# A change to a kernel

A Trainium2 kernel in Tile. Each change is traced through the code before it is run; then its result is given, and at the end why.

## The inputs

From the reference program:

~~~python
D_MODEL = 2048
BATCH = 1
SEQ = 512
DEPTH = 1
CHUNK = 64
N_META = 16
SSM_WIDTH = D_MODEL // 2
SSM_GROUP = 16
SSM_GROUPS = SSM_WIDTH // SSM_GROUP
SSM_STATE = 64
SB_WIDTH = D_MODEL // 2
SB_HEADS = 8
SB_HEAD_DIM = SB_WIDTH // SB_HEADS
Q_BLOCK = 128
IN_WIDTH = 2 * SSM_WIDTH + 4 * SB_WIDTH
DEEPNORM_ALPHA = (2.0 * DEPTH) ** 0.25
DEEPNORM_BETA = (8.0 * DEPTH) ** -0.25
LN_EPS = 1e-5
DT_MIN = 1e-3
DT_MAX = 1e-1
kernel_name = "hybrid_s5_stickbreaking_gated_deepnorm"
~~~

The reference program's inputs, by name, type and shape:

~~~text
x: float32 [1, 512, 2048]
meta_tokens: float32 [16, 2048]
w_in: float32 [1, 2048, 6144]
ssm_lambda_re: float32 [1, 64, 64]
ssm_lambda_im: float32 [1, 64, 64]
ssm_log_dt: float32 [1, 64]
ssm_b_re: float32 [1, 64, 64, 16]
ssm_b_im: float32 [1, 64, 64, 16]
ssm_c_re: float32 [1, 64, 16, 64]
ssm_c_im: float32 [1, 64, 16, 64]
ssm_d: float32 [1, 64, 16]
w_glu: float32 [1, 1024, 2048]
b_glu: float32 [1, 2048]
w_branch_ssm: float32 [1, 1024, 2048]
w_branch_sb: float32 [1, 1024, 2048]
w_gate: float32 [1, 2048, 4096]
b_gate: float32 [1, 4096]
w_out: float32 [1, 2048, 2048]
ln_gain: float32 [1, 2048]
ln_bias: float32 [1, 2048]
~~~

## The kernel

This version passes the check below. Parts that the changes do not touch are left out, as marked.

~~~python
from contextlib import ExitStack
import concourse.bass as bass
import concourse.tile as tile
from concourse import mybir
from concourse._compat import with_exitstack
F32 = mybir.dt.float32
F32R = mybir.dt.float32r
BF16 = mybir.dt.bfloat16
I32 = mybir.dt.int32
ACTF = mybir.ActivationFunctionType
ALU = mybir.AluOpType
PSUM = bass.MemoryType.PSUM
DRAM = bass.MemoryType.DRAM
P = 128
D = 2048
KT = D // P
T = 8
NK = 66
MK = 2
L = T * NK
S = 512
SK = S // T
NM = T * MK
HALF = ((0, 256), (256, L))
LP = 576
NT = 8
NG = 8
HOLD = 7
ALPHA = 2.0 ** 0.25
EPS = 1e-5
RMAGIC = 12582912.0
# ... lines 32 to 52 left out
):
    nc = tc.nc
    V, A, PE, SP, G = nc.vector, nc.scalar, nc.tensor, nc.sync, nc.gpsimd
    def pool(name, bufs=1, space=None, side=None):
        kw = dict(name=name, bufs=bufs)
        if space is not None:
            kw["space"] = space
        else:
            kw["reuse_waits"] = "tile"
            if side is not None:
                kw["side"] = side
        st = ExitStack()
        p = st.enter_context(tc.tile_pool(**kw))
        return p, st
    dram = ctx.enter_context(tc.tile_pool(name="dram", bufs=1, space=DRAM))
    acc_p = ctx.enter_context(tc.tile_pool(name="acc", bufs=4, space=PSUM))
    aux_p = ctx.enter_context(tc.tile_pool(name="aux", bufs=2, space=PSUM))
    aux2_p = ctx.enter_context(tc.tile_pool(name="aux2", bufs=1, space=PSUM))
    const = ctx.enter_context(tc.tile_pool(name="const", bufs=1))
    top = ctx.enter_context(tc.tile_pool(name="top", bufs=1, side="right"))
    top.tile([P, 24], F32, name="toppad")
    raw_p = ctx.enter_context(tc.tile_pool(name="raw", bufs=3))
    hi_p = ctx.enter_context(tc.tile_pool(name="hi", bufs=3))
    lo_p = ctx.enter_context(tc.tile_pool(name="lo", bufs=3))
    NCH = wst.shape[0]
# ... lines 78 to 83 left out
    def tt(out, a, b, op, eng=V):
        eng.tensor_tensor(out, a, b, op)
    def split_lo(lo, src, hi):
        tt(lo, src, hi.bitcast(F32), ALU.subtract)
    def aux(two=False):
        if two:
            return aux2_p.tile([P, 1024], F32, name="aux2")
        return aux_p.tile([P, 512], F32, name="aux")
# ... lines 92 to 94 left out
    held = {}
    GATES = 96
    NSEV = KT
    NFAC = NCH + 3 * NSEV
# ... lines 99 to 101 left out
    def load_raw(c, p_=None, tag="raw", **kw):
        t = (p_ or raw_p).tile([P, 1024], F32, tag=tag, name="raw", **kw)
        SP.dma_start(out=t, in_=wst[use[c]])
        return t
    def load_upto(f):
        while issued[0] <= min(f, NFAC - 1):
            i = issued[0]
            pr = pair_of(i)
            if pr is None:
                raws[i] = load_raw(chunk_of(i))
            else:
                n_, x = pr
                c = GATES + 4 * n_
                w = sev.setdefault(n_, {})
                nx = sev.setdefault(n_ + 1, {})
                if i == GATES:
                    load_first(w, c)
                    load_second(w, c)
                if x == 1:
                    w["12"] = load_raw(c + 1)
                elif x == 5 and n_ < NSEV - 1:
                    load_first(nx, c + 4)
                elif x == 6 and n_ < NSEV - 1:
                    load_second(nx, c + 4)
            issued[0] += 1
    def load_first(w, c):
        w["11"] = load_raw(c)
        w["22"] = load_raw(c + 3, sev["p"], "r22", bufs=2)
    def load_second(w, c):
        w["21"] = load_raw(c + 2)
    summed = [GATES]
    def sums_upto(f):
        while summed[0] <= min(f, GATES + 7 * NSEV - 1):
            n_, x = pair_of(summed[0])
            w = sev[n_]
            if x == 0:
                w["s1"] = sev["p"].tile([P, 1024], F32, tag="s1", name="s1")
                tt(w["s1"], w["21"], w["22"], ALU.add)
            elif x == 1:
                w["s2"] = sev["p"].tile([P, 1024], F32, tag="s2", name="s2")
                tt(w["s2"], w["s1"], w["11"], ALU.subtract)
            elif x == 2:
                tt(w["21"], w["11"], w["21"], ALU.subtract)
            elif x == 4:
                tt(w["s2"], w["12"], w["s2"], ALU.subtract)
            summed[0] += 1
    FACTOR = ("11", "s2", "s1", "21", "12", "s2", "22")
    def prep_upto(f):
        while prepped[0] <= min(f, NFAC - 1):
            i = prepped[0]
            pr = pair_of(i)
            t = raws.pop(i) if pr is None else sev[pr[0]][FACTOR[pr[1]]]
            hp, lp = held.get(i, (hi_p, lo_p))
            h = hp.tile([P, 1024], F32R, tag="hi", name="whi")
            lo = lp.tile([P, 1024], F32R, tag="lo", name="wlo")
            A.copy(h, t)
            if GATES - 1 <= i + 1:
                sums_upto(i + 1)
            split_lo(lo, t, h)
            his[i], los[i] = h, lo
            prepped[0] += 1
    def mm3(o, ah, al, bh, bl, start, stop, **kw):
        PE.matmul(o, ah, bh, start=start, stop=False, **kw)
        PE.matmul(o, ah, bl, start=False, stop=False, **kw)
        PE.matmul(o, al, bh, start=False, stop=stop, **kw)
    jk = lambda ap, n: ap.rearrange("p (j k) -> p j k", k=n)
    nat = lambda ap: ap.rearrange("p (k j) -> p j k", j=T)
    ud = [dram.tile([P, L], F32, name=f"ud{i}") for i in range(NT)]
    zd = [dram.tile([P, S], F32, name=f"zd{i}") for i in range(NT)]
    gd = [dram.tile([P, S], F32, name=f"gd{i}") for i in range(NT)]
    od = [dram.tile([P, S], F32, name=f"od{i}") for i in range(NT)]
    gtd = [dram.tile([P, S], F32, name=f"gtd{i}") for i in range(2 * KT)]
    sd = [dram.tile([16, NG * 240], F32, name=f"sd{i}") for i in range(NT)]
    pvd = [dram.tile([T, 64, 64], F32, name=f"pvd{r}") for r in range(2)]
# ... lines 176 to 179 left out
    def run_fillers():
        while fillers and fillers[0][0] <= piece[0]:
            fillers.pop(0)[1]()
    def schedule(items):
        fillers.extend((piece[0] + p_, f) for p_, f in items)
        fillers.sort(key=lambda t: t[0])
    def slot(pieces, finish=None, chunks=1, ahead=2, soon=False):
        c = ctr[0]
        while pend and soon:
            pend.pop(0)()
        prep_upto(c + chunks - 1 + ahead)
        while pend:
            pend.pop(0)()
        h = [his.pop(c + x) for x in range(chunks)]
        lo = [los.pop(c + x) for x in range(chunks)]
        if chunks == 1:
            h, lo = h[0], lo[0]
        for k, f in enumerate(pieces):
            if k == 5 and ahead:
                load_upto(c + chunks - 1 + ahead + 3)
            run_fillers()
            f(h, lo)
            piece[0] += 1
        ctr[0] += chunks
        if finish is not None:
            pend.append(finish)
    with tc.manual_schedule():
        xp, x_st = pool("x", side="left")
        Xh = xp.tile([P, KT, LP], F32R, name="Xh")
        Xl = xp.tile([P, KT, LP], F32R, name="Xl")
        cp, c_st = pool("ssmc", side="right")
        ma, ma_st = pool("mainA", side="right")
        tp, t_st = pool("tmp", side="right")
        lr = tp.tile([P, P], F32, name="lr")
        li = tp.tile([P, P], F32, name="li")
        dt = tp.tile([P, P], F32, name="dt")
        xts = {}
        def load_x(c, n):
            xt = tp.tile([P, 2, L], F32, tag="xt", bufs=4, name="xt")
            SP.dma_start(out=xt[:, 0:n, :], in_=xT[:, c:c + n, :])
            xts[c] = xt[:, 0:n, :], n
            for e in range(1, n):
                xts[c + e] = xt[:, e:e + 1, :], 0
        def split_x(c):
            x, n = xts[c]
            r = x[:, 0, :].rearrange("p (j k) -> p j k", k=NK)[:, :, MK:NK]
            h, lo = jk(Xh[:, c, 0:S], SK), jk(Xl[:, c, 0:S], SK)
            A.copy(h, r)
            if n:
                m = x.rearrange("p c (j k) -> p c j k", k=NK)[:, :, :, 0:MK]
                mh_, ml_ = (t[:, c:c + n, S:L].rearrange("p c (j k) -> p c j k", k=MK) for t in (Xh, Xl))
                A.copy(mh_, m)
            split_lo(lo, r, h)
            if n:
                split_lo(ml_, m, mh_)
        held[3] = (tp, tp)
        first, last_ = slice(0, 256), slice(256, 1024)
        def load_part(c, cs_):
            if c not in raws:
                raws[c] = raw_p.tile([P, 1024], F32, tag="raw", name="raw")
            SP.dma_start(out=raws[c][:, cs_], in_=wst[c][:, cs_])
        def prep_part(c, cs_):
            if c not in his:
                his[c] = hi_p.tile([P, 1024], F32R, tag="hi", name="whi")
                los[c] = lo_p.tile([P, 1024], F32R, tag="lo", name="wlo")
            A.copy(his[c][:, cs_], raws[c][:, cs_])
            split_lo(los[c][:, cs_], raws[c][:, cs_], his[c][:, cs_])
        wz = tp.tile([P, 256], F32R, name="wz")
        V.memset(wz.bitcast(F32), 0.0)
        wo_ = aux()
        for _ in range(14):
            PE.matmul(wo_[:, 0:256], wz[:, 0:P], wz, start=True, stop=True)
        load_x(0, 1)
        load_part(0, first)
        load_part(1, first)
        load_x(1, 1)
        load_part(0, last_)
        load_part(1, last_)
        load_x(2, 2)
        load_x(4, 2)
        for t_, src in ((dt, ldt), (lr, lam[0]), (li, lam[1])):
            SP.dma_start(out=t_, in_=src)
        load_x(6, 2)
        split_x(0)
        prep_part(0, first)
        prep_part(1, first)
        split_x(1)
        prep_part(0, last_)
        prep_part(1, last_)
        issued[0] = prepped[0] = 2
        ident = const.tile([P, P], F32, name="ident")
        sgn2 = const.tile([P, 2], F32, name="sgn2")
        sgn, nsgn = sgn2[:, 0:1], sgn2[:, 1:2]
        bg = const.tile([P, 16], F32, name="bg")
        bga = const.tile([P, 32], F32, name="bga")
        masku = const.tile([P, P], F32, name="masku")
        maskl = const.tile([P, P], F32, name="maskl")
        def load_const():
            SP.dma_start(out=ident, in_=cid)
            SP.dma_start(out=sgn2, in_=csgn)
            SP.dma_start(out=bg, in_=bglu)
            SP.dma_start(out=bga, in_=bgate)
            SP.dma_start(out=masku, in_=cmask)
        one = const.tile([P, 1], F32, name="one")
        G.memset(one, 1.0)
        nt_ = [0]
        def tmp(e, tag="g"):
            nt_[0] += 1
            return tp.tile([P, P], F32, tag="ds" + tag, bufs=11 if tag == "v" else 6, name=f"ds{nt_[0]}")
        def ts(o, a, s1, s2, op0, op1, e=V):
            e.tensor_scalar(o, a, s1, s2, op0, op1)
        def stt(o, a, s, b, op0, op1, e=V):
            if e is V:
                e.scalar_tensor_tensor(o, a, s, b, op0, op1)
            else:
                t = tp.tile([P, P], F32, tag="sttg", bufs=2, name="sttg")
                e.tensor_single_scalar(t, a, s, op0)
                tt(o, t, b, op1, e)
        def vexp(o, x0, e, tag):
            x = tmp(e, tag)
            ts(x, x0, -200.0, 100.0, ALU.max, ALU.min, e)
            yield
            n = tmp(e, tag)
# ... lines 303 to 317 left out
            n1 = tmp(e, tag)
            ts(n1, n, -126.0, 127.0, ALU.max, ALU.min, e)
            yield
            n2 = tmp(e, tag)
            tt(n2, n, n1, ALU.subtract, e)
            yield
            ts(n2, n2, -126.0, 127.0, ALU.max, ALU.min, e)
            yield
            s1 = tp.tile([P, P], I32, tag="ib", bufs=4, name="s1")
            ts(s1, n1, 127.0, 8388608.0, ALU.add, ALU.mult, e)
            yield
            s2 = tp.tile([P, P], I32, tag="ib", bufs=4, name="s2")
            ts(s2, n2, 127.0, 8388608.0, ALU.add, ALU.mult, e)
            yield
            stt(q, q, 1.0, s1.bitcast(F32), ALU.add, ALU.mult, e)
            yield
            tt(o, q, s2.bitcast(F32), ALU.mult, e)
            yield
        def vsincos(so, co, th, e, tag):
# ... lines 337 to 406 left out
            tt(so, so, t1, ALU.add, e)
            yield
            tt(t2, be, s, ALU.mult, e)
            yield
            tt(co, co, t2, ALU.subtract, e)
            yield
        cmt = {}
        def cmul(orr, oi, ar, ai, br, bi, shape, e):
            f = 1
            for s_ in shape[1:]:
                f *= s_
            dims = " ".join("abcd"[: len(shape) - 1])
            kw = {d: s_ for d, s_ in zip("abcd", shape[1:])}
            if e not in cmt:
                if e is G:
                    cmt[e] = [hs[:, 256 * (k % 2):256 * (k % 2 + 1)] for k in range(4)]
                else:
                    t = [tp.tile([P, 2, L], F32, tag="xt", bufs=4, name=f"cmv{k}") for k in range(2)]
                    cmt[e] = [t[k // 2][:, k % 2, :] for k in range(4)]
            tl = [t[:shape[0], :f].rearrange(f"p ({dims}) -> p {dims}", **kw) for t in cmt[e]]
            tt(tl[0], ar, br, ALU.mult, e)
            tt(tl[1], ai, bi, ALU.mult, e)
            yield
            tt(orr, tl[0], tl[1], ALU.subtract, e)
            tt(tl[2], ar, bi, ALU.mult, e)
            tt(tl[3], ai, br, ALU.mult, e)
            yield
            tt(oi, tl[2], tl[3], ALU.add, e)
            yield
        def power_table(tr, ti, n, w, e):
            m = 1
            while m < n:
                c = min(m, n - m)
                yield from cmul(
                    tr[:, m + 1:m + 1 + c, :], ti[:, m + 1:m + 1 + c, :],
                    tr[:, 1:1 + c, :], ti[:, 1:1 + c, :],
                    tr[:, m:m + 1, :].to_broadcast([P, c, w]),
                    ti[:, m:m + 1, :].to_broadcast([P, c, w]),
                    [P, c, w], e,
                )
                m += c
        mag = tp.tile([P, P], F32, name="mag")
        sn = tp.tile([P, P], F32, name="sn")
        cs = tp.tile([P, P], F32, name="cs")
        th = tp.tile([P, P], F32, name="th")
        be1 = cp.tile([P, T, 64], F32, name="be1")
        be2 = cp.tile([P, T, 64], F32, name="be2")
        frc = cp.tile([P, 64, 2], F32, name="frc")
        fic = cp.tile([P, 64, 2], F32, name="fic")
        mg8 = cp.tile([P, 64], F32, name="mg8")
        ebr = cp.tile([P, T, 64], F32, name="ebr")
        ebi = cp.tile([P, T, 64], F32, name="ebi")
        ear = cp.tile([P, 9, 64], F32, name="ear")
        eai = cp.tile([P, 9, 64], F32, name="eai")
        d0 = cp.tile([P, NG, NK], F32, name="d0")
        ut = cp.tile([P, NG * NK + 64], F32, name="ut")
        hs = cp.tile([P, NG * NK + 64], F32, name="hs")
        zer = tp.tile([16, 112], F32, name="zer")
        def params_a():
            yield from vexp(dt, dt, V, "m")
            tt(mag, lr, dt, ALU.mult)
            tt(th, li, dt, ALU.mult)
            yield
        def params_v():
            gens = [vsincos(sn, cs, th, V, "v"), vexp(mag, mag, V, "m")]
            while gens:
                for g in list(gens):
                    try:
                        next(g)
                    except StopIteration:
                        gens.remove(g)
                yield
        def params_g():
            tt(mg8, mag[:, 0:64], mag[:, 0:64], ALU.mult, G)
            tt(mg8, mg8, mg8, ALU.mult, G)
            tt(mg8, mg8, mg8, ALU.mult, G)
            yield from params_e()
        def params_w():
            pwr = tp.tile([P, T + 1, P], F32, name="pwr")
            pwi = tp.tile([P, T + 1, P], F32, name="pwi")
# ... lines 487 to 492 left out
            fr = tp.tile([P, P], F32, name="fr")
            fi = tp.tile([P, P], F32, name="fi")
# ... lines 495 to 504 left out
            tt(e2, nr, li, ALU.mult)
            yield
            tt(fr, fr, e1, ALU.add)
            tt(fi, fi, e2, ALU.subtract)
            tt(fr, fr, rden, ALU.mult)
            tt(fi, fi, rden, ALU.mult)
            yield
            yield from power_table(pwr, pwi, T, P, V)
            A.activation(be1, pwr[:, 0:T, 0:64], ACTF.Copy, scale=sgn)
            A.activation(be2, pwi[:, 0:T, 0:64], ACTF.Copy, scale=-1.0)
            A.copy(frc[:, :, 0], fr[:, 0:64])
            A.activation(fic[:, :, 0], fi[:, 0:64], ACTF.Copy, scale=nsgn)
            yield
            f4 = tmp(V, "m")[:, 0:64]
            yield from cmul(frc[:, :, 1], f4, fr[:, 0:64], fi[:, 0:64], pwr[:, 4, 0:64], pwi[:, 4, 0:64], [P, 64], V)
            A.activation(fic[:, :, 1], f4, ACTF.Copy, scale=nsgn)
            yield
            pvt = tp.tile([P, 2, L], F32, tag="xt", bufs=4, name="pvt")
            pvr, pvi = (pvt[0:64, k, 0:512].rearrange("p (a b) -> p a b", b=64) for k in range(2))
            yield from cmul(
                pvr, pvi, pwr[0:64, 1:T + 1, 64:128], pwi[0:64, 1:T + 1, 64:128],
                fr[0:64, None, 64:128].to_broadcast([64, T, 64]),
                fi[0:64, None, 64:128].to_broadcast([64, T, 64]),
                [64, T, 64], V,
            )
            pvt_.extend(((pvr, pvd[0]), (pvi, pvd[1])))
            yield
        def params_e():
            u0r, u0i = tmp(G)[:, 0:64], tmp(G)[:, 0:64]
            G.tensor_copy(u0r, cs[:, 0:64])
            ts(u0i, sn[:, 0:64], sgn, 0.0, ALU.mult, ALU.add, G)
            for step in range(6):
                if step == 3:
                    G.tensor_copy(ebr[:, 1, :], u0r)
                    G.tensor_copy(ebi[:, 1, :], u0i)
# ... lines 540 to 546 left out
        def drain(g):
            for _ in g:
                pass
# ... lines 550 to 555 left out
        def steps(g, at, end, n):
            def one_(g=g):
                next(g, None)
            return [(at + ((end - at) * k) // n, one_) for k in range(n)] + [(end, lambda: drain(g))]
        gv_, gw_ = params_v(), params_w()
        pvt_ = []
        def store_pv():
            for src, dst in pvt_:
                SP.dma_start(out=dst.rearrange("j g p -> g j p"), in_=src)
# ... lines 565 to 576 left out
        def open_main():
            nonlocal mp
            t_st.close()
            mp, st = pool("mainB", side="right")
            at = []
            for nm in ("h", "l"):
                at.append(mp.tile([P, 5, 256], F32R, name=f"at{nm}"))
            return st, at
        def tb(nm, shape, dt_=F32, bufs=1):
            return mp.tile(shape, dt_, tag=nm, bufs=bufs, name=nm)
        def ta(nm, shape, dt_=F32, bufs=1):
            return ma.tile(shape, dt_, tag=nm, bufs=bufs, name=nm)
        tiles = [{} for _ in range(NT)]
        def ssm_load(i):
            gs = slice(NG * i, NG * (i + 1))
            W = tiles[i]
            def f1():
                pp = tb("X1", [P, 2, NG, 64])
                W["pr"], W["pi"] = pp[:, 0], pp[:, 1]
                for r in range(2):
                    SP.dma_start(
                        out=pp[:, r].rearrange("p g q -> p (g q)"),
                        in_=bass.AP(pvd[r].tensor, pvd[r].offset + NG * 64 * i, [[4096, T], [0, 16], [1, NG * 64]]),
                    )
            def f2():
                bb_ = tb("X2", [P, 2, NG, 64])
                W["br"], W["bi"] = bb_[:, 0], bb_[:, 1]
                W["dd"] = tb("dd", [32, NG, 16])
                SP.dma_start(out=W["dd"], in_=dsk[:, gs, :])
                SP.dma_start(out=bb_, in_=brep[:, :, gs, :])
                cb = tb("cb", [P, 4, NG, 16])
                SP.dma_start(out=cb, in_=cbst[:, :, gs, :])
                for k, nm in enumerate(("c1", "c2", "b1", "b2")):
                    W[nm] = cb[:, k]
# ... lines 611 to 626 left out
        def ssm_stages(i):
            gs = slice(NG * i, NG * (i + 1))
            W = tiles[i]
            def s0():
                SP.dma_start(
                    out=ut[:, 0:NG * NK],
                    in_=bass.AP(ud[i].tensor, ud[i].offset, [[NK, T], [L, P], [1, NK]]),
                )
            def s1():
                vt = W["vt"] = tb("vt", [P, NG, 2, 64])
                t1, t2 = tb("tA", [P, NG, 64]), tb("tB", [P, NG, 64])
                tt(t1, W["pr"], W["br"], ALU.mult)
                tt(t2, W["pi"], W["bi"], ALU.mult)
                tt(vt[:, :, 0, :], t1, t2, ALU.subtract)
                t3, t4 = tb("tA", [P, NG, 64]), tb("tB", [P, NG, 64])
                tt(t3, W["pr"], W["bi"], ALU.mult)
                tt(t4, W["pi"], W["br"], ALU.mult)
                tt(vt[:, :, 1, :], t3, t4, ALU.add)
            def s1b():
                bb = W["bb"] = tb("bb", [P, NG, 2, 16])
                t5 = tb("tA", [P, NG, 2, 16])
                sh = [P, NG, 2, 16]
                tt(bb, W["b1"][:, :, None, :].to_broadcast(sh), frc[:, gs, :, None].to_broadcast(sh), ALU.mult)
                tt(t5, W["b2"][:, :, None, :].to_broadcast(sh), fic[:, gs, :, None].to_broadcast(sh), ALU.mult)
                tt(bb, bb, t5, ALU.add)
                dd = W["dd"]
                tt(dd, dd, ident[0:32, None, 0:16].to_broadcast([32, NG, 16]), ALU.mult)
            def s2(k):
                def f():
                    if k == 0:
                        W["ot"] = tb("ot", [P, NG, T, 16])
                        W["o2"] = tb("X1", [P, NG, T, 16])
                    if k < 2:
                        o, c, b = ((W["ot"], "c1", be1), (W["o2"], "c2", be2))[k]
                        tt(
                            o,
                            W[c][:, :, None, :].to_broadcast([P, NG, T, 16]),
                            b[:, :, gs].rearrange("p t g -> p g t")[:, :, :, None].to_broadcast([P, NG, T, 16]),
                            ALU.mult,
                        )
                    else:
                        tt(W["ot"], W["ot"], W["o2"], ALU.add)
                return f
            def s3():
                r = aux(True)
                rv = r[0:32, 0:512].rearrange("p (g t) -> p g t", t=64)
                for g in range(NG):
                    PE.matmul(
                        rv[:, g, :], W["bb"][:, g].rearrange("p v c -> p (v c)"),
                        W["ot"][:, g, 0:4].rearrange("p t c -> p (t c)"),
                        start=True, stop=True,
                    )
                W["rv"] = rv
            def s3b():
                rv = W["rv"]
                sev = tb("X1", [32, NG, 64])
                A.copy(sev[:, :, 16:64], rv[:, :, 16:64])
                tt(sev[:, :, 0:16], rv[:, :, 0:16], W["dd"], ALU.add)
                A.dma_start(
                    out=bass.AP(sd[i].tensor, sd[i].offset + 112, [[64, 2], [240, 16 * NG], [1, 64]]),
                    in_=sev.rearrange("p g t -> p (g t)"),
                )
            def s4():
                W["mt"] = tb("X2", [P, NG, P])
                SP.dma_start(
                    out=W["mt"],
                    in_=bass.AP(sd[i].tensor, sd[i].offset,
                                [[16, T], [NG * 240, 16], [240, NG], [1, P]]),
                )
                A.copy(d0[:, :, 1:NK], mg8[:, gs, None].to_broadcast([P, NG, NK - 1]))
            def s5():
                vp = aux(True).rearrange("p (g t) -> p g t", t=P)
                for g in range(NG):
                    PE.matmul(
                        vp[:, g, 0:NK], W["vt"][:, g].rearrange("p r q -> p (r q)"),
                        ut[:, g * NK:g * NK + NK], start=True, stop=True,
                    )
                W["vp"] = vp
            def s5a():
                vp = W["vp"]
                ec, es = W["ec"][:, :, 0:NK], W["es"][:, :, 0:NK]
                w1, w2 = tb("tA", [P, NG, NK]), tb("tB", [P, NG, NK])
                tt(w1, vp[:, :, 0:NK], ec, ALU.mult)
                tt(w2[0:64], vp[64:128, :, 0:NK], es[0:64], ALU.mult)
                tt(w2[64:128], vp[0:64, :, 0:NK], es[64:128], ALU.mult)
                W["w"] = (w1, w2)
            def s5b():
                w1, w2 = W["w"]
                tt(w1, w1, w2, ALU.add)
                zz = W["zz"] = tb("zz", [P, NG, NK])
                fl = lambda t: t.rearrange("p g k -> p (g k)")
                V.tensor_tensor_scan(fl(zz), fl(d0), fl(w1), 0.0, ALU.mult, ALU.add)
            def s5c():
                ec, es, zz = W["ec"][:, :, 0:NK], W["es"][:, :, 0:NK], W["zz"]
                hv = hs[:, 0:NG * NK].rearrange("p (g k) -> p g k", k=NK)
                h2 = tb("tB", [P, NG, NK])
                tt(h2[0:64], zz[64:128], es[0:64], ALU.mult)
                tt(h2[64:128], zz[0:64], es[64:128], ALU.mult)
                h1 = tb("tA", [P, NG, NK])
                tt(h1, zz, ec, ALU.mult)
                tt(hv, h1, h2, ALU.subtract)
            def s7():
                yp = aux(True).rearrange("p (g t) -> p g t", t=P)
                for g in range(NG):
                    PE.matmul(
                        yp[:, g, 0:SK], W["ot"][:, g].rearrange("p t c -> p (t c)"),
                        hs[:, g * NK + MK - 1:g * NK + MK - 1 + SK], start=True, stop=False,
                    )
                    PE.matmul(
                        yp[:, g, 0:SK], W["mt"][:, g, :],
                        ut[:, g * NK + MK:g * NK + MK + SK], start=False, stop=True,
                    )
                W["yp"] = yp
            def s7b():
                y = W["y"] = tb("zz", [P, NG, SK])
                A.copy(y, W["yp"][:, :, 0:SK])
            def s8():
                y = W["y"]
                t1 = tb("tA", [P, NG, SK])
                tt(t1, y, y, ALU.mult)
                V.tensor_scalar(t1, t1, 0.044715, 1.0, ALU.mult, ALU.add)
                tt(t1, t1, y, ALU.mult)
                sg = W["sg"] = tb("tB", [P, NG, SK])
                A.activation(sg, t1, ACTF.Sigmoid, scale=1.5957691216057308)
            def s9():
                z = tb("tA", [P, NG, SK])
                tt(z, W["y"], W["sg"], ALU.mult)
                A.dma_start(
                    out=bass.AP(zd[i].tensor, zd[i].offset, [[SK, T], [S, P], [1, SK]]),
                    in_=z.rearrange("p g k -> p (g k)"),
                )
            a = [(13, s1), (16, s1b), (20, s2(0)), (24, s2(1)), (26, s2(2)), (38, s3), (40, s3b), (46, s4)]
            if i == 0:
                a = [(24, s1), (27, s1b), (29, s2(0)), (31, s2(1)), (33, s2(2)), (47, s3), (49, s3b), (55, s4)]
            y = 3 if i == 0 else 0
            return [(0, s0)] + a + [
                (50 + y, s5), (52 + y, s5a), (55 + y, s5b), (57 + y, s5c), (66 + y, s7), (69 + y, s7b), (71 + y, s8), (74 + y, s9)]
        SCALE = 1.0 / float(P) ** 0.5
        NKEY = [16 + 128 * (b + 1) for b in range(4)]
        KOFF = [0, 144, 416, 816]
        heads = {}
        def att_stages(h):
            hd = heads[h]
            W = {}
            ev = []
            def evac(dst, src):
                A.copy(dst[0], src)
                ev.append((dst, src))
            def evb():
                for dst, src in ev:
                    split_lo(dst[1], src, dst[0])
                ev.clear()
            def v1():
                vp = aux()
                for m in range(4):
                    PE.transpose(vp[:, m * P:(m + 1) * P], hd["vT"][:, 16 + m * P:16 + (m + 1) * P], ident)
                vh = W["vh"] = tb("vh", [P, 5, P], F32R)
                vl = W["vl"] = tb("vl", [P, 5, P], F32R)
                v4 = vp.rearrange("p (m d) -> p m d", d=P)
                evac([vh[:, 1:5, :], vl[:, 1:5, :]], v4)
            def v0():
                vp = aux()[0:16, 0:128]
                PE.transpose(vp, hd["vT"][:, 0:16], ident)
                evac([W["vh"][0:16, 0, :], W["vl"][0:16, 0, :]], vp)
                W["A"] = tb("Aall", [P, 1344])
            def zblk(b):
                def f():
                    n = NKEY[b]
                    qs = slice(128 * b, 128 * (b + 1))
                    cuts = [(0, 264), (264, 264)] if b == 3 else [(0, max(n, 256))]
                    sg = tb("sg", [P, L])
                    kp = tb("kp", [P, L], F32, 2)
                    for k0, kn in cuts:
                        o = aux()[:, 0:kn]
                        ks = slice(k0, k0 + kn)
                        PE.matmul(o, hd["qh"][:, qs], hd["kh"][:, ks], start=True, stop=False)
                        PE.matmul(o, hd["qh"][:, qs], hd["kl"][:, ks], start=False, stop=False)
# ... lines 804 to 809 left out
            def zb(b):
                def f():
# ... lines 812 to 814 left out
                    V.memset(ab[:, n - 1:n], 1.0)
                    dg = slice(n - 128, n)
                    tt(kp[:, dg], kp[:, dg], masku, ALU.max)
                    V.tensor_tensor_scan(
                        ab[:, 0:n - 1][:, ::-1], kp[:, 1:n][:, ::-1], one.to_broadcast([P, n - 1]), 1.0,
# ... lines 820 to 824 left out
            def trA(o, b, m):
                k0 = KOFF[b] + (0 if m == 0 else 16 + 128 * (m - 1))
                kn = 16 if m == 0 else 128
                PE.transpose(o, W["A"][:, k0:k0 + kn], ident)
            def t01():
                ps = aux()
                trA(ps[:, 0:128], 0, 1)
                trA(ps[:, 128:256], 1, 1)
                trA(ps[:, 256:384], 1, 2)
                evac([t[:, 1, :] for t in at], ps[:, 0:256])
                evac([t[:, 4, 128:256] for t in at], ps[:, 256:384])
            def t0():
                ps = aux()
                for b in range(4):
                    trA(ps[0:16, 128 * b:128 * (b + 1)], b, 0)
                evac([t[0:16, 2, :] for t in at], ps[0:16, 0:256])
                evac([t[0:16, 0, :] for t in at], ps[0:16, 256:512])
            def t23a():
                ps = aux()
                for m in (1, 2):
                    for b in (2, 3):
                        o = 256 * (m - 1) + 128 * (b - 2)
                        trA(ps[:, o:o + 128], b, m)
                evac([t[:, 1:3, :] for t in at], ps.rearrange("p (m q) -> p m q", q=256))
            def t23b():
                ps = aux()
                trA(ps[:, 0:128], 2, 3)
                trA(ps[:, 128:256], 3, 3)
                trA(ps[:, 256:384], 3, 4)
                evac([t[:, 3, :] for t in at], ps[:, 0:256])
                evac([t[:, 4, 128:256] for t in at], ps[:, 256:384])
            def av(hb):
                def f():
                    o = aux()
                    keys = [(0, 2), (1, 1), (2, 4)] if hb == 0 else [(m, m) for m in range(5)]
                    for x, (m, sl) in enumerate(keys):
                        r = slice(0, 16) if m == 0 else slice(0, P)
                        mm3(o[:, 0:256], W["vh"][r, m, :], W["vl"][r, m, :], at[0][r, sl, :], at[1][r, sl, :],
                            x == 0, x == len(keys) - 1)
                    W["o"] = o
                return f
            def avb(hb):
                def f():
                    o = W["o"]
                    if hb == 0:
                        W["og"] = ta("gsig", [P, S])
                    ks = slice(32 * hb, 32 * (hb + 1))
                    tt(jk(W["og"], SK)[:, :, ks], nat(o[:, 0:256]), jk(hd["gs"], SK)[:, :, ks], ALU.mult)
                    if hb == 1:
                        A.dma_start(out=od[h], in_=W["og"])
                return f
# ... lines 876 to 880 left out
        def new_acc():
            return acc_p.tile([P, 512], F32, name="acc")
        def unit_full(finish, ahead=2):
            aa = [new_acc() for _ in range(2)]
            for half in range(2):
                def mk(kk, half=half):
                    def f(h, lo):
                        c = 8 * half + kk
                        ws = slice(kk * P, (kk + 1) * P)
                        for e, (x0, x1) in enumerate(HALF):
                            mm3(aa[e][:, 0:x1 - x0], h[:, ws], lo[:, ws], Xh[:, c, x0:x1], Xl[:, c, x0:x1],
                                c == 0, c == KT - 1)
                    return f
                slot([mk(kk) for kk in range(8)], (lambda: finish(aa)) if half else None, ahead=ahead)
        def unit_real(finish):
            a = new_acc()
            for half in range(2):
                def mk(kk, half=half):
                    def f(h, lo):
                        c = 8 * half + kk
                        ws = slice(kk * P, (kk + 1) * P)
                        mm3(a, h[:, ws], lo[:, ws], Xh[:, c, 0:S], Xl[:, c, 0:S],
                            c == 0, c == KT - 1)
                    return f
                slot([mk(kk) for kk in range(8)], (lambda: finish(a)) if half else None)
        def parts(t, aa):
            n = t[:, NM:L].rearrange("p (k j) -> p k j", j=T)
            kj = lambda ap, n_: ap.rearrange("p (j k) -> p k j", k=n_)
            yield n[:, :, 0:4], kj(aa[0][:, 0:256], SK)
            yield n[:, :, 4:8], kj(aa[1][:, 0:256], SK)
            yield t[:, 0:NM].rearrange("p (k j) -> p k j", j=T), kj(aa[1][:, 256:272], MK)
        late = [lambda c=c: split_x(c) for c in range(1, KT)]
        early = []
        def unit_pair(fa, fb):
            acs = [[new_acc() for _ in range(2)] for _ in range(2)]
            for half in range(2):
                def mk(kk, half=half):
                    def f(h, lo):
                        c = 8 * half + kk
                        ws = slice(kk * P, (kk + 1) * P)
                        for x in range(2):
                            for e, (x0, x1) in enumerate(HALF):
                                mm3(acs[x][e][:, 0:x1 - x0], h[x][:, ws], lo[x][:, ws],
                                    Xh[:, c, x0:x1], Xl[:, c, x0:x1], c == 0, c == KT - 1)
                    return f
                slot([mk(kk) for kk in range(8)], (lambda: (fa(acs[0]), fb(acs[1]))) if half else None,
                     chunks=2, ahead=0)
        schedule([(k, lambda c=c: load_x(c, 2)) for k, c in ((2, 8), (3, 10), (4, 12), (6, 14))]
                 + [(max(c - 2, 0), late[c - 1]) for c in range(2, KT)]
                 + [(0, lambda: load_upto(2)), (1, lambda: load_upto(3)), (2, load_const), (5, lambda: prep_upto(2)),
                    (6, lambda: prep_upto(3)), (9, lambda: load_upto(5)), (11, lambda: prep_upto(4)),
                    (13, lambda: load_upto(7)), (14, lambda: prep_upto(5))])
        at = None
        for i in range(NT):
            def fin_u(aa, i=i):
                u = ta("us", [P, L])
                uj = jk(u, NK)[:, ::-1, :]
                A.copy(uj[:, 0:4, MK:NK], jk(aa[0][:, 0:256], SK))
                A.copy(uj[:, 4:8, MK:NK], jk(aa[1][:, 0:256], SK))
                A.copy(uj[:, :, 0:MK], jk(aa[1][:, 256:272], MK))
                A.dma_start(out=ud[i], in_=u)
            def fin_g(a, i=i):
                t = ta("gsig", [P, S])
                A.activation(t, a, ACTF.Sigmoid)
                g_ = ta("gs", [P, S], F32, 2)
                tt(g_, a, t, ALU.mult)
                heads.setdefault(i, {})["gs"] = g_
            def fin_v(aa, i=i):
                v = ta("vT", [P, L])
                for d, a in parts(v, aa):
                    A.copy(d, a)
                heads.setdefault(i, {})["vT"] = v
            def fin_k(aa, i=i):
                kh, kl = ta("kh", [P, L], F32R), ta("kl", [P, L], F32R)
                for (d, a), (l_, _) in zip(parts(kh, aa), parts(kl, aa)):
                    A.copy(d, a)
                    split_lo(l_, a, d)
                heads[i]["kh"], heads[i]["kl"] = kh, kl
            def fin_q(a, i=i):
                qh, ql = ta("qh", [P, S], F32R), ta("ql", [P, S], F32R)
                kj = lambda ap: ap.rearrange("p (k j) -> p k j", j=T)
                ak = a.rearrange("p (j k) -> p k j", k=SK)
                A.copy(kj(qh), ak)
                split_lo(kj(ql), ak, kj(qh))
                heads[i]["qh"], heads[i]["ql"] = qh, ql
# ... lines 966 to 984 left out
        def fin_gs(a, j):
            t = sev["p"].tile([P, S], F32, tag="ga", bufs=2, name="gsg") if sev else ta("us", [P, L])[:, 0:S]
            A.activation(t, a, ACTF.Sigmoid)
            tt(t, a, t, ALU.mult)
            A.dma_start(out=gd[j], in_=t)
        zst = {}
        sevst = {}
        def open_sev():
            mb_st.close()
            ma_st.close()
            c_st.close()
            sev["p"], sevst["w"] = pool("sev", side="right")
            sevst["t4"] = sev["p"].tile([P, 8, 256], F32, name="t4r")
            sevst["tp"], sevst["t"] = pool("sevt", side="right")
            for x in "123":
                for nm in "hl":
                    sevst[x + nm] = sevst["tp"].tile([P, 8, 256], F32R, name=f"T{x}{nm}")
            sevst["xp"], sevst["x"] = pool("sevx", side="right")
        def load_b(c):
            t = sevst["xp"].tile([P, 2, L], F32, tag="xb", bufs=2, name="xb")
            for e in range(2):
                SP.dma_start(out=t[:, e, :], in_=xT[:, c + 8 * e, :])
            sevst["x", c] = t
# ... lines 1008 to 1028 left out
        tmpl = lambda nm, b=1: zst["p"].tile([P, S], F32, tag=nm, bufs=b, name=nm)
        t4h, t4l = Xh[:, 0:8, 256:512], Xl[:, 0:8, 256:512]
        def split_t4(c):
            cs_ = slice(c, c + 2)
            A.copy(t4h[:, cs_, :], sevst["t4"][:, cs_, :])
            split_lo(t4l[:, cs_, :], sevst["t4"][:, cs_, :], t4h[:, cs_, :])
        def open_z():
            sevst["t"].close()
            zst["p"], zst["st"] = pool("z", side="right")
            zst["h"] = zst["p"].tile([P, NT, S], F32R, name="zh")
            zst["l"] = zst["p"].tile([P, NT, S], F32R, name="zl")
        def load_z(j):
            t = zst["p"].tile([P, S], F32, tag="zt", bufs=NT, name="zt")
            SP.dma_start(out=t, in_=zd[j])
            zst["t", j] = t
        def split_z(j):
            t = zst.pop(("t", j))
            A.copy(zst["h"][:, j, :], t)
            split_lo(zst["l"][:, j, :], t, zst["h"][:, j, :])
        def pair(j):
            tw = lambda nm, n=256: sev["p"].tile([P, n], F32, tag=nm, bufs=2, name=nm)
            a, b, c = (new_acc()[:, 0:256] for _ in range(3))
            W = {}
# ... lines 1052 to 1060 left out
            def sig(u, half, src):
                A.activation(W[u][:, 256 * half:256 * half + 256], src, ACTF.Sigmoid,
                             bias=bga[:, KT * u + j:KT * u + j + 1])
            def e0():
                W["p1"] = tw("p1")
                A.copy(W["p1"], a)
            def e1():
                W["u2"] = tw("u2")
                tt(W["u2"], b, W["p1"], ALU.add)
            def e3():
                W[1] = tw("gb", S)
                t = tw("u3")
                tt(t, b, W["p1"], ALU.add)
                tt(t, t, c, ALU.add)
                sig(1, 1, t)
            def e4():
                W[0] = tw("ga", S)
                sig(0, 0, a)
            def e5():
                tt(W["u2"], W["u2"], c, ALU.add)
                sig(0, 1, W["u2"])
                A.dma_start(out=gtd[j], in_=W[0])
            def e6():
                tt(W["p1"], W["p1"], b, ALU.add)
                sig(1, 0, W["p1"])
                A.dma_start(out=gtd[KT + j], in_=W[1])
            for x, (o, bh, bl, first_) in enumerate(ops):
                def mk(kk, o=o, bh=bh, bl=bl, first_=first_, x=x):
                    def f(h, lo):
                        ws = slice(kk * P, (kk + 1) * P)
                        mm3(o, h[:, ws], lo[:, ws], bh[:, kk, :], bl[:, kk, :], first_ and kk == 0, kk == 7,
                            skip_group_check=True)
                    return f
                if j == KT - 1 and x == 4:
                    schedule([(0, open_z)] + [(0, lambda k=k: load_z(k)) for k in range(NT)]
                             + [(10 + 2 * k, lambda k=k: split_z(k)) for k in range(NT - 1)] + [(23, lambda: split_z(NT - 1))])
                slot([mk(kk) for kk in range(8)], (e0, e1, None, e3, e4, e5, e6)[x], soon=True)
        schedule([(4 + 6 * k, lambda k=k: split_t4(2 * k)) for k in range(4)])
        for j in range(KT):
            pair(j)
        run_fillers()
# ... lines 1102 to 1106 left out
        sh_ = sop.tile([P, NT, S], F32R, name="sh")
        sl_ = sop.tile([P, NT, S], F32R, name="sl")
        ohp, oh_st = pool("oh", side="left")
        oh_ = ohp.tile([P, NT, S], F32R, name="oh")
        ol_ = ohp.tile([P, NT, S], F32R, name="ol")
        def unit_act(src, finish):
            a = new_acc()
            def mk(kk):
                def f(h, lo):
                    ws = slice(kk * P, (kk + 1) * P)
                    mm3(a, h[:, ws], lo[:, ws], src[0][:, kk, :], src[1][:, kk, :], kk == 0, kk == 7)
                return f
            slot([mk(kk) for kk in range(8)], lambda: finish(a))
        hold = {}
        def fin_ga(a, j):
            hold["a"] = a
            hold["t2"] = tmpl("zt", NT)
            SP.dma_start(out=hold["t2"], in_=gd[j])
        def fin_gb(a, j):
            t = tmpl("gsg", 2)
            A.activation(t, a, ACTF.Sigmoid, bias=bg[:, 8 + j:9 + j])
            t1 = tmpl("gsg", 2)
            V.scalar_tensor_tensor(t1, hold["a"], bg[:, j:j + 1], t, ALU.add, ALU.mult)
            tt(t1, t1, hold["t2"], ALU.mult)
            A.copy(sh_[:, j, :], t1)
            split_lo(sl_[:, j, :], t1, sh_[:, j, :])
        def load_o(j):
            t = ohp.tile([P, S], F32, tag="otl", bufs=1, name="otl")
            SP.dma_start(out=t, in_=od[j])
            A.copy(oh_[:, j, :], t)
            split_lo(ol_[:, j, :], t, oh_[:, j, :])
# ... lines 1138 to 1146 left out
        mh = mp_.tile([P, KT, S], F32R, name="mh")
        ml = mp_.tile([P, KT, S], F32R, name="ml")
        ctp, ct_st = pool("ct", side="right")
        gts = {}
        def load_gates(j):
            g = gts[j] = ctp.tile([P, 2, S], F32, tag="gt", bufs=3, name="gt")
            for e in range(2):
                SP.dma_start(out=g[:, e, :], in_=gtd[KT * e + j])
        def fin_ys(a, j):
            g = gts[j]
            tt(g[:, 0, :], a, g[:, 0, :], ALU.mult)
        def fin_yb(a, j):
            g = gts.pop(j)
            tt(g[:, 1, :], a, g[:, 1, :], ALU.mult)
            tt(g[:, 0, :], g[:, 0, :], g[:, 1, :], ALU.add)
            A.copy(mh[:, j, :], g[:, 0, :])
            split_lo(ml[:, j, :], g[:, 0, :], mh[:, j, :])
        load_gates(0)
        load_gates(1)
        schedule([(16 * j - 10, lambda j=j: load_gates(j)) for j in range(2, KT)])
        for j in range(KT):
            unit_act((sh_, sl_), lambda a, j=j: fin_ys(a, j))
            unit_act((oh_, ol_), lambda a, j=j: fin_yb(a, j))
# ... lines 1170 to 1181 left out
        xs = [fp.tile([P, D], F32, name=f"xs{t}") for t in range(4)]
        bs = [fp.tile([P, 4, 6], F32, name=f"bs{t}") for t in range(4)]
        gain = fp.tile([P, D], F32, name="gain")
        bias = fp.tile([P, D], F32, name="bias")
        xro, oro = xr.rearrange("(k j) d -> j k d", j=T), out[0].rearrange("(k j) d -> j k d", j=T)
        def load_xs(t):
            for y in range(2):
                SP.dma_start(out=xs[t][SK * y:SK * (y + 1), :], in_=xro[2 * t + y])
# ... lines 1190 to 1192 left out
        wu = fp.tile([P, 1], F32, name="wu")
        def fin_out(a, n, t):
            ns = slice(512 * n, 512 * (n + 1))
            V.scalar_tensor_tensor(xs[t][:, ns], xs[t][:, ns], ALPHA, a, ALU.mult, ALU.add)
        def stats(n, t):
            V.bn_stats(bs[t][:, n, :], xs[t][:, 512 * n:512 * (n + 1)])
        def ln(t):
            ag = fp.tile([P, 2], F32, tag="ag", bufs=2, name="ag")
            V.bn_aggr(ag, bs[t].rearrange("p n s -> p (n s)"))
            v = fp.tile([P, 1], F32, tag="v", bufs=2, name="v")
            V.tensor_scalar(v, ag[:, 1:2], EPS, 0.0, ALU.add, ALU.add)
            sq_ = fp.tile([P, 1], F32, tag="sq", bufs=2, name="sq_")
            A.activation(sq_, v, ACTF.Sqrt)
            r = fp.tile([P, 1], F32, tag="r", bufs=2, name="r")
            e = fp.tile([P, 1], F32, tag="e", bufs=2, name="e")
            cuts = [0, 384, 960, 1536, 2048] if t == 3 else [0, 512, 1024, 1536, 2048]
            cols = [slice(x, y) for x, y in zip(cuts, cuts[1:])]
            root = [
                lambda: V.reciprocal(r, sq_),
# ... lines 1212 to 1218 left out
            for k, c_ in enumerate(cols):
                V.scalar_tensor_tensor(xs[t][:, c_], xs[t][:, c_], r, bias[:, c_], ALU.mult, ALU.add)
                if t < 3 and k % 2 == 0:
                    continue
                d = c_ if t == 3 else slice(c_.stop - 1024, c_.stop)
                for y in range(2):
                    (A if t == 3 and y else SP).dma_start(out=oro[2 * t + y][:, d], in_=xs[t][SK * y:SK * (y + 1), d])
        def out_piece(aa, t, e, q, x=None):
            def f(h, lo):
                if x is not None:
                    h, lo = h[x], lo[x]
                c = 2 * q + e
                ws = slice(512 * e, 512 * (e + 1))
                ts_ = slice(P * t, P * (t + 1))
                mm3(aa[t], mh[:, c, ts_], ml[:, c, ts_], h[:, ws], lo[:, ws], c == 0, c == KT - 1)
            return f
        for n in range(4):
# ... lines 1236 to 1240 left out
            for q in range(8 if n < 3 else 8 - HOLD):
                def fin(n=n, aa=aa):
                    for t in range(4):
                        fin_out(aa[t], n, t)
                        stats(n, t)
                slot([out_piece(aa, t, e, q) for e in range(2) for t in range(4)],
                     fin if q == 7 else None, ahead=1 + max(0, 8 * n + q - 24 + HOLD))
        A.activation(wu, one, ACTF.Sqrt)
        c = ctr[0]
# ... lines 1250 to 1261 left out
MIX_ORDER = []
for _j in range(KT - 2):
    MIX_ORDER += [("g", _j), ("b", _j)]
MIX_ORDER += [("g", KT - 2), ("g", KT - 1), ("b", KT - 2), ("b", KT - 1)]
def _pio2_parts():
    from fractions import Fraction
# ... lines 1268 to 1279 left out
def kernel(x, meta_tokens, w_in, ssm_lambda_re, ssm_lambda_im, ssm_log_dt,
# ... lines 1281 to 1289 left out
    h = np.concatenate([meta, x], axis=0)
    xT = h.reshape(NK, T, KT, P).transpose(3, 2, 1, 0).reshape(P, KT, L)
    def units(w):
        k, m = w.shape
        return w.reshape(k // 1024, 8, P, m // P, P).transpose(3, 0, 2, 1, 4).reshape(m // P, k // 1024, P, 1024)
# ... lines 1295 to 1322 left out
    rep = lambda a: np.tile(a.transpose(2, 0, 1), (T, 1, 1))
# ... lines 1324 to 1339 left out
    args = [nc.dram_tensor(k, a.shape, _mybir.dt.from_np(a.dtype), kind="ExternalInput").ap() for k, a in arrays.items()]
    args.append(nc.dram_tensor("out", (1, S, D), F32, kind="ExternalOutput").ap())
# ... lines 1342 to 1346 left out
~~~

## The check

Each version is built for the chip and then run in the instruction-level simulator with its race detector on. The run must end, and the outputs must be finite and agree with the reference within bounds. A version can fail by a data race, a semaphore race, a deadlock, NaN or inf, wrong values, a read of memory that it has not written, or a refusal by the build. The simulator fills memory that was never written with NaN and refuses most reads of bytes that still belong to an earlier tile. Tile gives a tile its slot at its first write; tiles of one tag take their slots in the order in which the code first writes them, while other ready work may be reordered; a deadlock over slots is found when the kernel is built.

## Change 1, to the kernel above

~~~diff
--- before.py
+++ after.py
@@ -215,7 +215,7 @@
         dt = tp.tile([P, P], F32, name="dt")
         xts = {}
         def load_x(c, n):
-            xt = tp.tile([P, 2, L], F32, tag="xt", bufs=4, name="xt")
+            xt = tp.tile([P, 2, L], F32, tag="xt", bufs=5, name="xt")
             SP.dma_start(out=xt[:, 0:n, :], in_=xT[:, c:c + n, :])
             xts[c] = xt[:, 0:n, :], n
             for e in range(1, n):
@@ -249,21 +249,29 @@
         wo_ = aux()
         for _ in range(14):
             PE.matmul(wo_[:, 0:256], wz[:, 0:P], wz, start=True, stop=True)
+        mid = slice(256, 640)
+        last_ = slice(640, 1024)
         load_x(0, 1)
         load_part(0, first)
         load_part(1, first)
         load_x(1, 1)
+        load_part(0, mid)
+        load_part(1, mid)
+        load_x(2, 1)
+        load_x(3, 1)
         load_part(0, last_)
         load_part(1, last_)
-        load_x(2, 2)
         load_x(4, 2)
+        load_x(6, 2)
         for t_, src in ((dt, ldt), (lr, lam[0]), (li, lam[1])):
             SP.dma_start(out=t_, in_=src)
-        load_x(6, 2)
         split_x(0)
         prep_part(0, first)
         prep_part(1, first)
         split_x(1)
+        prep_part(0, mid)
+        prep_part(1, mid)
+        split_x(2)
         prep_part(0, last_)
         prep_part(1, last_)
         issued[0] = prepped[0] = 2
@@ -421,7 +429,7 @@
                 if e is G:
                     cmt[e] = [hs[:, 256 * (k % 2):256 * (k % 2 + 1)] for k in range(4)]
                 else:
-                    t = [tp.tile([P, 2, L], F32, tag="xt", bufs=4, name=f"cmv{k}") for k in range(2)]
+                    t = [tp.tile([P, 2, L], F32, tag="xt", bufs=5, name=f"cmv{k}") for k in range(2)]
                     cmt[e] = [t[k // 2][:, k % 2, :] for k in range(4)]
             tl = [t[:shape[0], :f].rearrange(f"p ({dims}) -> p {dims}", **kw) for t in cmt[e]]
             tt(tl[0], ar, br, ALU.mult, e)
@@ -519,7 +527,7 @@
             yield from cmul(frc[:, :, 1], f4, fr[:, 0:64], fi[:, 0:64], pwr[:, 4, 0:64], pwi[:, 4, 0:64], [P, 64], V)
             A.activation(fic[:, :, 1], f4, ACTF.Copy, scale=nsgn)
             yield
-            pvt = tp.tile([P, 2, L], F32, tag="xt", bufs=4, name="pvt")
+            pvt = tp.tile([P, 2, L], F32, tag="xt", bufs=5, name="pvt")
             pvr, pvi = (pvt[0:64, k, 0:512].rearrange("p (a b) -> p a b", b=64) for k in range(2))
             yield from cmul(
                 pvr, pvi, pwr[0:64, 1:T + 1, 64:128], pwi[0:64, 1:T + 1, 64:128],
@@ -757,7 +765,7 @@
                 )
             a = [(13, s1), (16, s1b), (20, s2(0)), (24, s2(1)), (26, s2(2)), (38, s3), (40, s3b), (46, s4)]
             if i == 0:
-                a = [(24, s1), (27, s1b), (29, s2(0)), (31, s2(1)), (33, s2(2)), (47, s3), (49, s3b), (55, s4)]
+                a = [(24, s1b), (27, s2(0)), (30, s2(1)), (34, s2(2)), (42, s1), (47, s3), (49, s3b), (55, s4)]
             y = 3 if i == 0 else 0
             return [(0, s0)] + a + [
                 (50 + y, s5), (52 + y, s5a), (55 + y, s5b), (57 + y, s5c), (66 + y, s7), (69 + y, s7b), (71 + y, s8), (74 + y, s9)]
@@ -926,7 +934,7 @@
                 slot([mk(kk) for kk in range(8)], (lambda: (fa(acs[0]), fb(acs[1]))) if half else None,
                      chunks=2, ahead=0)
         schedule([(k, lambda c=c: load_x(c, 2)) for k, c in ((2, 8), (3, 10), (4, 12), (6, 14))]
-                 + [(max(c - 2, 0), late[c - 1]) for c in range(2, KT)]
+                 + [(max(c - 2, 0), late[c - 1]) for c in range(3, KT)]
                  + [(0, lambda: load_upto(2)), (1, lambda: load_upto(3)), (2, load_const), (5, lambda: prep_upto(2)),
                     (6, lambda: prep_upto(3)), (9, lambda: load_upto(5)), (11, lambda: prep_upto(4)),
                     (13, lambda: load_upto(7)), (14, lambda: prep_upto(5))])
~~~

### Trace

1. The diff, in order.
- `load_x`: tag `xt` in pool `tmp` goes from 4 to 5 slots, each 2·528·4 = 4224 B.
- Prologue: chunks 0 and 1 load and split in three column ranges, 0:256, 256:640 and 640:1024. Columns 2 and 3 of x load singly. `load_x(6, 2)` moves ahead of the `dt`/`lr`/`li` loads, and `split_x(2)` runs in the prologue.
- `cmul` (`cmv`) and `pvt`: the same tag gets `bufs=5`.
- `ssm_stages`, i == 0: s1b 24, s2(0) 27, s2(1) 30, s2(2) 34, s1 42. They were s1 24, s1b 27, s2 at 29/31/33. Tags: X1, X2, tA, tB, vt, bb, ot.
- Late splits start at c = 3 in place of 2.

2. Space. The `xt` growth is 4224 B, so the sum is worth forming.
- `x`: 2·16·576·4 = 73728. `raw`/`hi`/`lo`: 3·3·4096 = 36864. `const`, with small tiles padded to 32 B: 1792. `top`: 96.
- `ssmc`: 4096 + 1024 + 256 + 4096 + 4608 + 2112 + 4736 = 20928.
- `mainA`: 2112 + 2048 + 4096 + 2112 + 4224 + 4096 = 18688.
- `tmp`: 1536 + 21120 + 8192 + 1024 + 5632 + 3072 + 3072 + 2048 + 2048 + 448 + 9216 + 1024 = 58432.
- Total: 210528 B. The Trainium skill's SBUF page gives about 208 KiB usable, which leaves about 2,300 B. Parts of `params_w` and `vsincos` are left out, so this total is not complete. The printed tiles fit; the unseen ones cannot be counted.

3. Coverage of the split loads. Is every column of `raws[0]`, `his[0]` and `los[0]` written? `first` is 0:256, `mid` 256:640 and the new `last_` 640:1024, 1024 columns without gap or overlap. `prep_part` names the same three slices after each `load_part`. The matmul slices are 128 wide, and 256 and 640 are multiples of 128. Covered.

4. Columns 2 and 3 of x. `load_x(2, 1)` sets `xts[2]` with n = 1, and `load_x(3, 1)` sets `xts[3]` with n = 1. `split_x(2)` writes `Xh[:, 2, 0:512]` and, through `t[:, c:c + n, S:L]`, its meta columns. Column 3 formerly got its meta columns from the n = 2 split of column 2. Now `late[2]`, the lambda for c = 3, runs at piece 1 with n = 1 and writes them itself. `range(3, KT)` drops only c = 2, which the prologue has done. Nothing is missing or doubled.

5. Rotation of `xt`. First writes run x0, x1, x2, x3, x4, x6, x8, x10, x12, x14, cmv0, cmv1, pvt. With five slots:
- x6 takes the slot of x0 and waits for `split_x(0)`, which stands later in code but on ScalarE and VectorE.
- x8 (piece 2) follows x1. x10 (piece 3) follows x2. x12 (piece 4) follows x3, split at piece 1. x14 (piece 6) follows x4, whose splits are at pieces 2 and 3.
- cmv0 follows x6 (pieces 4, 5), cmv1 follows x8 (6, 7), pvt follows x10 (8, 9). Before, these three waited for x8, x10 and x12, so every wait is earlier now.

6. Does x6 ahead of `dt` on the SP queue close a cycle? x6 waits for the readers of x0. Those are `A.copy` and `split_lo` in `split_x(0)`; they need x0 alone and stand first after the wz memset. Neither reads `dt`. The queue moves on and `dt` arrives later. No cycle.

7. The reordered stages for i = 0. Plain inputs first: s1b reads `b1`, `b2`, `frc`, `fic`, `dd` and `ident`, none made by s1. s2 reads `c1`, `c2`, `be1`, `be2`. `vt`, written by s1 at 42, is first read by s5 at 53. No value is read before its writer.

8. Tags tA and tB. Among the printed tiles the order becomes t5 (s1b), then t1, t2, t3, t4 (s1), then w1, w2. Each one's readers come before the next tile's first write. Tag X2: `bb_` is read by s1 at 42 and succeeded by `mt` in s4 at 55. Also in order.

9. Tag X1, `bufs=1` by the default of `tb`. Tiles in code: `pp = tb("X1", [P, 2, NG, 64])` in the load, then `W["o2"] = tb("X1", [P, NG, T, 16])` in s2(0), then `sev` in s3b. Who reads `pp`? `W["pr"]` and `W["pi"]`, in s1's four multiplies only. The first write of `o2` is in s2(1), `tt(o, ...)` with k = 1 on VectorE. Formerly s1 was at 24 and that write at 31. Now the write is at 30 and the readers of `pp` at 42.

10. Could `pp` be first written after `o2`, so that X1 turns the other way? Part of `ssm_load` is left out, and so is the line that schedules it. The diff does not alter that schedule, and the earlier version read `W["pr"]` at 24, so f1 runs in code before offset 24. `pp` therefore owns the only X1 slot ahead of `o2`.

11. Consequence. The slot of `pp` is released when all its accessors are done, the last being `tt(t4, W["pi"], W["br"], ALU.mult)` at 42. The `o2` write at 30 needs that slot. Both run on VectorE (`eng=V` by default), under `tc.manual_schedule()`, with the write earlier in the stream. So s1 cannot pass the blocked write. In step 6 the readers stood on other engines; here write and readers share one. The write waits for s1, and s1 stands behind the write.

12. Could something free it? Only s1 moved ahead of s2(1) by the scheduler, and s1's own inputs are ready by then. The manual schedule block speaks for the written order. s2(2) at 34 reads `o2` and is behind the same block, and so is everything after.

13. Forecast. The xt rotation and the split loads hold; space is narrow but not shown to overflow. The fault met first is the X1 slot: `o2` is written at 30 while `pp` is still to be read at 42 by the same engine. The build should find a circular wait over that slot.

Verdict before the run: it deadlocks (chance of passing: 6 in 100).

### Result

The version deadlocked.

~~~text
DeadlockException: Deadlock detected!
Tile raw_1415 (needed by I-1416, InstDMACopy from kernel.py::104) is waiting for a slot of tag 'raw' (without tag= or offset=, a tile's tag is its name) of pool 'raw' (bufs=3); all of that tag's slots are held by raw_1231, raw_1296, raw_1354.
Tile X1_1346 (needed by I-1359, InstTensorTensor from kernel.py::85) is waiting for a slot of tag 'X1' (without tag= or offset=, a tile's tag is its name) of pool 'mainB' (bufs=1); all of that tag's slots are held by X1_1141.
Tile whi_1542 (needed by I-1544, InstTensorCopy from kernel.py::157) is waiting for a slot of tag 'hi' of pool 'hi' (bufs=3); all of that tag's slots are held by whi_1326, whi_1368, whi_1442.
Tile aux_1509 (needed by I-1510, InstMatmult from kernel.py::164) is waiting for a slot of tag 'aux' (without tag= or offset=, a tile's tag is its name) of pool 'aux' (bufs=2); all of that tag's slots are held by aux_1389, aux_1423.
If the tiles on a line above must be live at the same time, raise bufs= for their tag or give some of them another tag.
  line 1350, in kernel: with _tile.TileContext(nc) as tc:
~~~

## Trying a fix

Steps 9 to 11 found it: X1_1346 is `o2`, first written by I-1359 through `tt` at line 85, and X1_1141 is `pp`, which s1 still reads at 42. For i == 0, `o2` needs a different slot; `vt` is free until s1.

~~~diff
--- before.py
+++ after.py
@@ -664,5 +664,5 @@
                     if k == 0:
                         W["ot"] = tb("ot", [P, NG, T, 16])
-                        W["o2"] = tb("X1", [P, NG, T, 16])
+                        W["o2"] = tb("vt" if i == 0 else "X1", [P, NG, T, 16])
                     if k < 2:
                         o, c, b = ((W["ot"], "c1", be1), (W["o2"], "c2", be2))[k]
~~~

Both tiles of `vt` take 4096 B, so space is unchanged. For i == 0, `o2` is written at 30 and last read at 34, before s1 writes `vt` at 42; `sev` takes X1 from `pp` at 49. Later groups keep X1, because their `vt` lives past `o2`. Left-out stages could still hide a conflict with the late s1, but the printed users of tA, tB and X2 stay in order. Chance of passing: 90 in 100.

The patched version passed the check.

The run confirms that the circular wait over X1 is gone and that the patched build, unchanged in size for the printed tags, passes; it was not run on a chip. The patch cures the fault and gives up no part of the change: s1 stays at 42, and its write of `vt` follows the last read of `o2` at 34 on the same engine. Placing s1 before 30 would also mend it, but would take back that move.

## Why change 1 failed

A slot of a `bufs=1` tag passes on only after the last read of the tile that holds it, so on one engine that `tc.manual_schedule()` keeps in order that read has to come before the next tile's first write. The one slot comes from the default of `tb`, the order from `tc.manual_schedule()`. Before the change, s1 at 24 stood ahead of s2(1) at 31, which kept that order.

On a chip. The build stops while the instructions are being ordered, so no program exists and nothing reaches a chip.

The trace in hindsight. The forecast was right. Steps 9 to 11 decided it, and they hold.

Step 7 rests partly on left-out lines: `s1b` moved from 27 to 24 and reads `frc` and `fic`, while the printed code does not show when `params_w` is stepped. The patched version keeps `s1b` at 24 and passes, so these values are written in time. Step 10 infers the early `pp` write from the old read at 24, and the message bears it out. The patched version also keeps `bufs=5` and the new prologue; its pass settles the space doubt of step 2 and agrees with steps 3 to 6.

To carry over. When stages that share a `bufs=1` tag are reordered under `tc.manual_schedule()`, place the first write of the later tile, not its `tb()` call, against the last read of the earlier one; if both run on the same engine and the write comes first, they block each other.
